# A change to a kernel

A Trainium2 kernel in raw Bass. Each change is traced through the code before it is run; then its result is given, and at the end why.

## The inputs

From the reference program:

~~~python
D_MODEL = 1024
BATCH = 1
SEQ = 512
DEPTH = 2
HEAD_DIM = 64
FOX_HEADS = 8
NSA_HEADS = 8
NSA_KV_HEADS = 2
NSA_GROUP = NSA_HEADS // NSA_KV_HEADS
CMP_BLOCK = 32
CMP_STRIDE = 16
CMP_HIDDEN = 4 * HEAD_DIM
SEL_BLOCK = 64
SEL_TOPK = 16
WINDOW = 512
Q_BLOCK = 128
ROPE_THETA = 500000.0
ROPE_DIM = HEAD_DIM // 4
D_FF = 4 * D_MODEL
RMS_EPS = 1e-6
FORGET_BIAS_INIT = 3.0
FORCE_SCORE = 1e6
NEG_BIG = -1e30
FOX_W = FOX_HEADS * HEAD_DIM
NSA_W = NSA_HEADS * HEAD_DIM
KV_W = NSA_KV_HEADS * HEAD_DIM
SPLITS = (FOX_W, FOX_W, FOX_W, FOX_HEADS, NSA_W, 6 * KV_W, 3 * NSA_HEADS, D_MODEL, D_MODEL)
D_IN = sum(SPLITS)
GRID_W = 64
ROPE_THETA_2 = 10000.0
EPS = 1e-6
PLE_DIM = 256
MLA_HEADS = 8
MLA_Q_LORA = 256
MLA_KV_LORA = 128
MLA_NOPE = 64
MLA_ROPE = 32
MLA_V = 64
GLA_HEADS = 4
GLA_DK = 64
GLA_DV = 128
GLA_GATE_RANK = 16
GLA_GATE_NORM = 16.0
GLA_CHUNK = 64
GQA_HEADS = 16
GQA_KV_HEADS = 4
GQA_HEAD_DIM = 64
N_EXPERTS = 16
EC_CAPACITY_FACTOR = 2
EXPERT_FF = 1024
def setup_inputs(seed=0):
    out = dict(first_inputs(seed))
    for name, value in second_inputs(seed + 1).items():
        if name != "x":
            out[name + "_2"] = value
    return out
def setup_inputs(seed=0):
    import zlib
    import numpy as np
    out = dict(_drawn_inputs(seed))
    spreads = {}
    factors = {'norm_mix': 5.205,
     'b_forget': 3.276,
     'cmp_pos': 8.0,
     'cmp_b1': 8.0,
     'cmp_b2': 6.051,
     'norm_mlp': 3.282,
     'mla_q_norm_2': 8.0,
     'mla_kv_norm_2': 8.0,
     'gla_gate_b_fwd_2': 8.0,
     'gla_gate_w_bwd_2': 3.178,
     'gla_gate_b_bwd_2': 8.0,
     'gla_norm_2': 8.0,
     'gqa_q_norm_2': 8.0,
     'gqa_k_norm_2': 8.0,
     'ple_gate_b_2': 8.0}
    for name, (base, spread) in spreads.items():
        noise = np.random.default_rng([zlib.crc32(name.encode()), seed]).standard_normal(out[name].shape)
        drawn = base * np.exp(spread * noise) if base else spread * noise
        out[name] = __import__('jax').numpy.asarray(drawn.astype(out[name].dtype))
    for name, factor in factors.items():
        out[name] = (out[name] * factor).astype(out[name].dtype)
    return out
~~~

## The kernel

This version passes the check below. Parts that the changes do not touch are left out, as marked.

~~~python
from contextlib import ExitStack, contextmanager
import itertools
import numpy as np
import concourse.bass as bass
from concourse import mybir
F32 = mybir.dt.float32
F32R = mybir.dt.float32r
U32 = mybir.dt.uint32
ALU = mybir.AluOpType
ACT = mybir.ActivationFunctionType
AX = mybir.AxisListType
P = 128
T = 512
TT = T // P
# ... lines 15 to 18 left out
RING = 4
# ... lines 20 to 71 left out
    bank = SEMS.banks[SEMS.now]
# ... lines 73 to 94 left out
class Ring:
    def __init__(self, nc, ctx):
        self.slots = ctx.enter_context(sbuf(nc, "w_ring", [P, RING, SLOT], F32))
        self.sets = [[ctx.enter_context(nc.semaphore(f"w_ready{a}{s}")) for s in range(RING)] for a in range(2)]
# ... lines 99 to 101 left out
    def prefetch(self, eng, tiles, n=RING):
        for s, t in enumerate(tiles[:n]):
            for dst, src in t.load(self.slot(s, t.kc, t.n)):
                eng.dma_start(dst, src).then_inc(self.sets[self.now][s], 16)
# ... lines 106 to 122 left out
def gemm(nc, label, ps, ring, tiles, pre=0, nxt=(), lead=None, also=(), side=None, banks=NB, kept=None):
    rms = lead.rms if lead else None
    n_w = sum(t.kc > 0 for t in tiles)
    ready = ring.sets[ring.now] if n_w else ()
    ring.now ^= n_w > 0
    with ExitStack() as ctx:
# ... lines 129 to 134 left out
        def home(n):
            return whole.index(n) % SPLITS
        def last_in_home(n):
            return whole[whole.index(n) - SPLITS] if whole.index(n) >= SPLITS else None
# ... lines 139 to 144 left out
        landed, per_slot = [], [0] * RING
        for n, t in enumerate(tiles[:n_w]):
            per_slot[n % RING] += 16 * len(t.load(ring.slot(n, t.kc, t.n)))
            landed.append(per_slot[n % RING])
# ... lines 149 to 159 left out
        bank = [k % banks if o.bank is None else o.bank for k, o in enumerate(outs)]
        before = [max((j for j in range(k) if bank[j] == bank[k] and (outs[j].a or outs[j].v)), default=None) for k in range(len(outs))]
        names = "out_done hi_done split evac_a evac_v chain_a chain_v also flipped lead_hi lead_done"
        with stage(nc, label, f"{names} {side.names}" if side else names, clear=ready) as (block, s):
            s.update(done_a=done_a, done_v=done_v)
            @block.sync
            def _(sp):
# ... lines 167 to 185 left out
                for j, t in enumerate(nxt[:RING]):
# ... lines 187 to 189 left out
                    for dst, src in t.load(ring.slot(j, t.kc, t.n)):
                        sp.dma_start(dst, src).then_inc(ring.sets[ring.now][j], 16)
# ... lines 192 to 194 left out
            def _(pe):
# ... lines 196 to 201 left out
                for n, t in enumerate(tiles):
# ... lines 203 to 207 left out
                    for o in outs_of[n]:
# ... lines 209 to 228 left out
                        for j, (lhsT, rhs) in enumerate(o.mm):
                            if k == 0 and n_w and j % 3 == 0 and j // 3 in cuts[:-1]:
                                pe.wait_ge(s.split, cuts.index(j // 3) + 1)
# ... lines 232 to 237 left out
            def _(act):
                chain = Chain(act, s.chain_a)
                def split(n):
                    if n >= n_w:
                        return
                    act.wait_ge(ready[n % RING], landed[n])
# ... lines 244 to 294 left out
                        dve.tensor_tensor(marks.lo[:, m:m + 1], ring.slots[:, n % RING, 0:1], marks.hi[:, m:m + 1].bitcast(F32), ALU.subtract).then_inc(s.split, 1)
                        return
                    used = tiles[n].kc * tiles[n].n
                    at = homes[home(n)]
                    dve.tensor_tensor(at.lo[:, 0:used], ring.slots[:, n % RING, 0:used], at.hi[:, 0:used].bitcast(F32), ALU.subtract).then_inc(s.split, 1)
                def flipped_lo(j0, j1):
                    for j in range(j0, j1):
                        dve.wait_ge(s.lead_hi, j + 1)
                        dve.scalar_tensor_tensor(lead.dst.lo[:, j, :], ps[:, j, :], rms.gain[:, j:j + 1] if rms else 1.0,
                                                 lead.dst.hi[:, j, :].bitcast(F32), ALU.mult, ALU.subtract).then_inc(s.lead_done, 1)
                split(0)
                if lead:
                    flipped_lo(first if n_w and parts > 1 else 0, lead.n)
                if side and LEAD in side.dve:
                    side.dve[LEAD](dve, s)
                for n in range(len(tiles)):
                    for m in ahead_of(n):
                        split(m)
                    for k in range(last[n] - len(outs_of[n]), last[n]):
                        o = outs[k]
                        if side and k in side.dve:
                            side.dve[k](dve, s)
                        if o.v:
                            if o.a:
                                dve.wait_ge(s.evac_a, done_a[k])
                            else:
                                dve.wait_ge(s.out_done, k + 1)
                            o.v(dve, ps[0:o.rows, bank[k], 0:o.cols], Names(chain=chain, s=s, k=k, done_a=done_a, done_v=done_v)).then_inc(s.evac_v, 1)
                if side and len(outs) in side.dve:
                    side.dve[len(outs)](dve, s)
            if side:
                @block.gpsimd
                def _(pool):
                    side.pool(pool, s)
def fm(w, acts, c0, rows, ks, **evac):
    return out(rows, T, [m for j, k in enumerate(ks) for m in products(w[:, j, c0:c0 + rows], acts[:, k, :])], **evac)
def tm(w, acts, i, c0, cols, ks, **evac):
    return out(P, cols, [m for j, k in enumerate(ks) for m in products(acts[:, k, i * P:(i + 1) * P], w[:, j, c0:c0 + cols])], **evac)
def to(dst, eng, scale=1.0, func=ACT.Copy):
    if eng == "A":
        return dict(a=lambda e, p, st: e.activation(dst, p, func, scale=scale))
    return dict(v=lambda e, p, st: e.tensor_scalar(dst, p, scale, None, ALU.mult))
def split_into(nc, label, jobs):
    with stage(nc, label, "hi_done done") as (block, s):
        @block.scalar
        def _(act):
            for src, dst, scale in jobs:
                act.activation(dst.hi, src, ACT.Copy, scale=1.0 if scale is None else scale).then_inc(s.hi_done, 1)
        @block.vector
        def _(dve):
            for n, (src, dst, scale) in enumerate(jobs):
                dve.wait_ge(s.hi_done, n + 1)
                if scale is None:
                    ins = dve.tensor_tensor(dst.lo, src, dst.hi.bitcast(F32), ALU.subtract)
                else:
                    ins = dve.scalar_tensor_tensor(dst.lo, src, scale, dst.hi.bitcast(F32), ALU.mult, ALU.subtract)
                ins.then_inc(s.done, 1)
def flip_into(nc, label, ps, C, jobs):
    with stage(nc, label, "flipped evac_a evac_v") as (block, s):
        @block.tensor
        def _(pe):
            for n, (src, _) in enumerate(jobs):
                if n >= NB:
                    pe.wait_ge(s.evac_v if n % 2 else s.evac_a, (n - NB) // 2 + 1)
                for i in range(TT):
                    mm = pe.transpose(ps[:, n % NB, i * P:(i + 1) * P], src(i), C.ident[:, :])
                mm.then_inc(s.flipped, 1)
        @block.scalar
        def _(act):
            for n, (_, dst) in enumerate(jobs):
                if n % 2 == 0:
                    act.wait_ge(s.flipped, n + 1)
                    act.activation(dst, ps[:, n % NB, :], ACT.Copy).then_inc(s.evac_a, 1)
        @block.vector
        def _(dve):
            for n, (_, dst) in enumerate(jobs):
                if n % 2:
                    dve.wait_ge(s.flipped, n + 1)
                    dve.tensor_copy(dst, ps[:, n % NB, :]).then_inc(s.evac_v, 1)
S_BANK, T_BANK, O_BANK = 0, 4, 6
# ... lines 375 to 381 stand in the diff
    def first_q(kb):
        return kb * P if kind == "causal" else 0
    by_act = [i in (1, 2) for _, i in units]
    def on_act(u):
        return sum(by_act[:u + 1])
    def parts_of(u):
        return 2 if kind == "causal" and units[u][1] == TT - 1 else 1
    def on_dve(u):
        return sum(parts_of(v) for v in range(u + 1) if not by_act[v])
    def closes(g):
        return g == len(groups) - 1 or groups[g + 1].chunk != groups[g].chunk
    chunks_done = [sum(closes(j) for j in range(g + 1)) for g in range(len(groups))]
# ... lines 394 to 404 stand in the diff
            probs = sb("probs", [P, LAG + 1, 2, T])
        probsT = sb("probsT", [P, sets, 2, TT, T])
        top, total, inv = (sb(n, [P, 8, 2]) for n in ("top", "total", "inv"))
        if cmp:
            pc, pcT, c_small = scratch[:, 0:2, :].rearrange("p a (i r n) -> p a i r n", i=TT, r=4), scratch[:, 2:4, :], sb("csmall", [P, 2, 32])
        names = "scored peaked maxed exped inverse normed flipped copied_a copied_v mixed o_hi o_done"
        if cmp:
            names += " sel_made c_scored c_max c_less c_exped c_sum c_inverse c_normed c_flipped c_copied"
        with stage(nc, label, names) as (block, s):
            def landing(g, i):
                n = keys(i)
                src = ps[:, T_BANK:T_BANK + 2, :].rearrange("p b n -> p (b n)")[:, 0:2 * n]
                return probsT[:, g % sets, :, 0:n // P, i * P:(i + 1) * P], src.rearrange("p (a k q) -> p a k q", a=2, q=P)
            def landed(eng, u, parts=None):
                if on_act(u):
                    eng.wait_ge(s.copied_a, on_act(u))
                if on_dve(u):
                    eng.wait_ge(s.copied_v, on_dve(u) - (parts_of(u) - parts if parts else 0))
            @block.sync
            def _(sp):
                ring.prefetch(sp, nxt, 2 if cmp else RING)
            @block.tensor
            def _(pe):
                def scores(u):
                    g, i = units[u]
                    n = keys(i)
                    if u >= 2:
                        pe.wait_ge(s.exped, 2 * (u - 1))
                    banks = [ps[:, S_BANK + 2 * (u % 2) + a, :] for a in range(2)]
                    more = []
                    for a in range(2):
                        if groups[g].bias:
                            more.append((a, *groups[g].bias(a, n), 0, n))
                    for a in range(2):
                        q, k = groups[g].qk(a)
                        mm = pe.matmul(banks[a][:, 0:n], q[:, i * P:(i + 1) * P], k[:, 0:n], start=True, stop=not more)
                    if cmp and u == 0:
                        pe.wait_ge(s.sel_made, 1)
                    for j, (a, lhsT, rhs, lo, hi) in enumerate(more):
                        mm = pe.matmul(banks[a][:, lo:hi], lhsT, rhs, start=False, stop=(j >= len(more) - 2))
                    mm.then_inc(s.scored, 1)
                def flip(u):
                    g, i = units[u]
                    n = keys(i)
                    pe.wait_ge(s.normed, u + 1)
                    if u >= 1:
                        landed(pe, u - 1)
                    flat = ps[:, T_BANK:T_BANK + 2, :].rearrange("p b n -> p (b n)")
                    for a in range(2):
# ... lines 454 to 463 stand in the diff
                            pe.wait_ge(s.o_done, chunks_done[g] - closes(g) - 1)
                        if pieces[g]:
                            r = groups[g].cmp
                            for a in range(2):
# ... lines 468 to 478 stand in the diff
                        pe.matmul(ps[:, 6 + a, :], C.ident_r[:, :], C.cmp_neg[:, :, :].unsqueeze(2).broadcast_to([P, TT, 4, 32]), start=True, stop=False)
                def cmp_scores():
                    for i in range(TT):
                        for pr in range(4):
                            for a in range(2):
                                q, k = cmp.qk(pr, a)
                                c0 = 128 * i + 32 * pr
                                mm = pe.matmul(ps[:, 6 + a, c0:c0 + 32], q[:, i * P:(i + 1) * P], k, start=False, stop=(i == TT - 1 and pr == 3))
                    mm.then_inc(s.c_scored, 1)
                def cmp_flip():
                    pe.wait_ge(s.c_normed, 1)
                    for a in range(2):
                        for i in range(TT):
                            mm = pe.transpose(ps[:, 6 + a, i * P:(i + 1) * P], pc[:, a, i, :, :].rearrange("p r n -> p (r n)"), C.ident[:, :])
                        mm.then_inc(s.c_flipped, 1)
                if cmp:
                    cmp_masks()
                for step in range(nu + LAG + 1 + TT):
                    if cmp and step == C_SCORES:
                        cmp_scores()
                    if step < nu:
# ... lines 500 to 508 stand in the diff
            def _(act):
                def exponentials(u):
                    g, i = units[u]
                    n = keys(i)
                    act.wait_ge(s.maxed, u + 1)
                    if u > LAG:
                        act.wait_ge(s.flipped, u - LAG)
                    if u >= 8:
                        act.wait_ge(s.inverse, u - 7)
                    for a in range(2):
                        act.activation(probs[:, u % (LAG + 1), a, 0:n], ps[:, S_BANK + 2 * (u % 2) + a, 0:n], ACT.Exp,
                                       bias=top[:, u % 8, a:a + 1], accum_out=total[:, u % 8, a:a + 1],
                                       scale=groups[g].sharp(i)[:, a:a + 1] if groups[g].sharp else 1.0 if mask is None else -1.0).then_inc(s.exped, 1)
                def take(u):
                    g, i = units[u]
                    if not by_act[u]:
# ... lines 525 to 531 stand in the diff
                        act.wait_ge(s.mixed, mixed_by[g])
                        act.activation(oT.hi[:, groups[g].chunk, :], ps[:, bank_of(g), :], ACT.Copy).then_inc(s.o_hi, 1)
                for step in range(nu + LAG + 2 + TT):
# ... lines 535 to 543 stand in the diff
                        act.wait_ge(s.c_flipped, 1)
                        act.activation(pcT[:, 0, :], ps[:, 6, :], ACT.Copy).then_inc(s.c_copied, 1)
                    if 0 <= step - LAG < nu:
                        take(step - LAG)
            @block.gpsimd
            def _(pool):
                for u in range(nu):
                    if cmp and u == C_SCORES + 2:
                        pool.wait_ge(s.c_inverse, 1)
                        shape = [P, 32, 32]
                        v = pc[:, :, :, :, :].rearrange("p a i r n -> p (a i r) n")
                        pool.tensor_tensor(v, v, c_small[:, 1, :].unsqueeze(2).broadcast_to(shape), ALU.mult).then_inc(s.c_normed, 1)
                    g, i = units[u]
                    n = keys(i)
                    pool.wait_ge(s.inverse, u + 1)
                    for a in range(2):
                        p = probs[:, u % (LAG + 1), a, 0:n]
                        gate = groups[g].gate(a, i) if groups[g].gate else C.ones[:, 0:1]
                        ins = pool.tensor_scalar(p, p, inv[:, u % 8, a:a + 1], gate, ALU.mult, ALU.mult)
                    ins.then_inc(s.normed, 1)
            @block.vector
            def _(dve):
                def peaks(u):
                    g, i = units[u]
                    dve.wait_ge(s.scored, u + 1)
                    b = S_BANK + 2 * (u % 2)
                    if mask is not None:
                        n = keys(i)
                        for a in range(2):
                            peak = dve.tensor_tensor_reduce(ps[:, b + a, 0:n], ps[:, b + a, 0:n], mask[:, T - n:T], -1.0, -3.0 * NEG,
                                                            ALU.add, ALU.min, top[:, u % 8, a:a + 1])
                        peak.then_inc(s.maxed, 1)
                        return
                    peak = dve.tensor_reduce(top[:, u % 8, :], ps[:, b:b + 2, 0:keys(i)], AX.X, ALU.max, negate=True)
                    if groups[g].sharp:
                        peak.then_inc(s.peaked, 1)
                        dve.wait_ge(s.peaked, u + 1)
                        peak = dve.tensor_tensor(top[:, u % 8, :], top[:, u % 8, :], groups[g].sharp(i), ALU.mult)
                    peak.then_inc(s.maxed, 1)
                def inverses(u):
                    g, i = units[u]
                    dve.wait_ge(s.exped, 2 * (u + 1))
                    if u >= 8:
                        dve.wait_ge(s.normed, u - 7)
                    dve.reciprocal(inv[:, u % 8, :], total[:, u % 8, :]).then_inc(s.inverse, 1)
                def take(u):
                    g, i = units[u]
                    if by_act[u]:
# ... lines 592 to 601 stand in the diff
                        c = groups[g].chunk
                        dve.wait_ge(s.o_hi, chunks_done[g])
                        dve.tensor_tensor(oT.lo[:, c, :], ps[:, bank_of(g), :], oT.hi[:, c, :].bitcast(F32), ALU.subtract).then_inc(s.o_done, 1)
                v = pc[:, :, :, :, :].rearrange("p a i r n -> p (a i r) n") if cmp else None
# ... lines 606 to 614 stand in the diff
                        inverses(step - 1)
                    if cmp and step == C_SCORES:
                        dve.wait_ge(s.c_scored, 1)
                        c_ps = ps[:, 6:8, :].rearrange("p a (j n) -> p (a j) n", n=32)
                        dve.tensor_reduce(c_small[:, 0, :], c_ps, AX.X, ALU.max).then_inc(s.c_max, 1)
                        dve.wait_ge(s.c_max, 1)
                        dve.tensor_tensor(v, c_ps, c_small[:, 0, :].unsqueeze(2).broadcast_to([P, 32, 32]), ALU.subtract).then_inc(s.c_less, 1)
                    if cmp and step == C_SCORES + 2:
                        dve.wait_ge(s.c_exped, 1)
                        dve.tensor_reduce(c_small[:, 0, :], v, AX.X, ALU.add).then_inc(s.c_sum, 1)
                        dve.wait_ge(s.c_sum, 1)
                        dve.reciprocal(c_small[:, 1, :], c_small[:, 0, :]).then_inc(s.c_sum, 1)
                        dve.wait_ge(s.c_sum, 2)
                        r = c_small[:, 1, :].rearrange("p (a i r) -> p a i r", a=2, i=TT)
                        for a in range(2):
                            ins = dve.tensor_tensor(r[:, a], r[:, a], cmp.gate[:, a], ALU.mult)
                        ins.then_inc(s.c_inverse, 1)
                    if cmp and step == C_FLIP:
                        dve.wait_ge(s.c_flipped, 2)
                        dve.tensor_copy(pcT[:, 1, :], ps[:, 7, :]).then_inc(s.c_copied, 1)
                    if 0 <= step - LAG < nu:
                        take(step - LAG)
def log_sigmoid(act, dve_ready, act_chain, z, t):
    act_chain.link(act.activation(t, z, ACT.Abs))
    act_chain.link(act.activation(t, t, ACT.Exp, scale=-1.0))
    act.activation(t, t, ACT.Ln, bias=1.0).then_inc(dve_ready, 1)
def first_tiles(w_in):
    return [tile(DC, 256, lambda slot, n=n: [(slot, W(w_in, DC, COL_QB + 256 * n, 256))], None) for n in range(2)]
def block1_layer(nc, ps, ring, C, x, I, l, pre, nxt):
    with ExitStack() as ctx:
        def sb(name, shape, c=ctx):
            return c.enter_context(sbuf(nc, name, shape, F32))
        w_in = I["w_in"][l]
        sga, sgb = sb("gate_a", [P, DC, T]), sb("gate_b", [P, DC, T])
        h = pair(nc, ctx, "h", [P, DC, T])
        y_tiles, mixed_of, oT_of = mix_tiles(I, l, sga, sgb)
        with ExitStack() as c2:
            kvc, qa = sb("kvc", [P, 4, T], c2), sb("qa", [P, 4, T], c2)
            kc2, vc2 = kvc[:, 0:2, :], kvc[:, 2:4, :]
            negc = c2.enter_context(sbuf(nc, "negc", [P, T], F32R))
            ka, va = (sb(n, [P, 4, T], c2) for n in ("ka", "va"))
            fg, qb = sb("fg", [32, T], c2), sb("qb", [P, 4, T], c2)
            ksd, kwd = (sb(n, [P, 2, T], c2) for n in ("ksd", "kwd"))
            vsw, g = sb("vsw", [P, TT, 256], c2), sb("g", [P, TT, 32], c2)
            later = sb("later", [P, T], c2)
            s8 = HD ** -0.5
            def columns(c0, dst, scale=1.0, j0=0):
                return tile(DC, 256, lambda slot: [(slot, W(w_in, DC, c0, 256))],
                            lambda w: [fm(w, h, 128 * j, P, range(DC), **to(dst[:, j0 + j, :], "AV"[j], scale)) for j in range(2)])
            def by_token(cols, outs):
                return tile(DC, 256, lambda slot: [(slot[:, :, a:a + w], W(w_in, DC, b, w)) for a, b, w in cols],
                            lambda w: [tm(w, h, i, 0, 256, range(DC), **to(outs[:, i, :], "AV"[i % 2])) for i in range(TT)])
            def heads(cols, evacs):
                return tile(DC, 256, lambda slot: [(slot[:, :, 128 * n:128 * n + 128], W(w_in, DC, c, 128)) for n, c in enumerate(cols)],
                            lambda w: [fm(w, h, 128 * n, P, range(DC), **evacs[n]) for n in range(2)])
            def both(dst, ahead):
                def part(e, copy, p):
                    n = 0 if e == "A" else 1
                    copy(dst[0:64, n, :], p[64 * n:64 * n + 64])
                    return copy(dst[64:128, n, 0:T - ahead], p[64 * n:64 * n + 64, ahead:T])
                return dict(a=lambda e, p, st: part("A", lambda o, i: e.activation(o, i, ACT.Copy), p),
                            v=lambda e, p, st: part("V", lambda o, i: e.tensor_copy(o, i), p))
            def gates(dst, c0, j0):
                return tile(DC, 256, lambda slot: [(slot, W(w_in, DC, c0, 256))],
                            lambda w: [fm(w, h, 128 * j, P, range(DC), **to(dst[:, j0 + j, :], "A", 1.0, ACT.Sigmoid)) for j in range(2)])
            narrow = tile(DC, 32, lambda slot: [(slot[:, :, 0:H1], W(w_in, DC, COL_F, H1)), (slot[:, :, H1:32], W(w_in, DC, COL_G, 24))],
                          lambda w: [fm(w, h, 0, 32, range(DC), **to(fg[:, :], "A"))])
            small, small_loads = compress_tables(nc, c2, I, l, (sga[0:1, 6, CMP_HID:2 * CMP_HID], sga[0:1, 7, P:P + CMP_HID]))
            tail = sb("n1_tables", [P, BANK], c2)
            side = prepare_beside(ps, C, I, fg, g, kvc, negc, (qb, ksd, kwd), sga, sgb, tail, small, small_loads)
            tiles = [columns(COL_QB + 256 * n, qb, s8, 2 * n) for n in range(2)]
            tiles += [heads([COL_KS, COL_KW], [both(ksd, 0), both(kwd, 0)])]
            tiles += [narrow, heads([COL_KC, COL_VC], [both(kc2, 1), both(vc2, 1)])]
            tiles += [columns(COL_QA + 256 * n, qa, s8, 2 * n) for n in range(2)]
            tiles += [columns(COL_KA + 256 * n, ka, 1.0, 2 * n) for n in range(2)]
            squeeze = [compressed(I["cmp_w1"][l], n, ps, C, side) for n in range(4)]
            values = [by_token([(0, COL_VA + 256 * n, 256)], va[:, :, 256 * n:256 * n + 256]) for n in range(2)]
            values.append(by_token([(0, COL_VS, 128), (128, COL_VW, 128)], vsw))
            tiles += [squeeze[0], values[0], squeeze[1], values[1], squeeze[2], values[2], squeeze[3]]
            tiles += [gates(dst, COL_GA + 1024 * m + 256 * n, 2 * n) for m, dst in enumerate((sga, sgb)) for n in range(4)]
# ... lines 695 to 699 left out
            with ExitStack() as c3:
# ... lines 701 to 703 left out
                groups = []
                for c in range(4):
                    groups.append(Names(chunk=c, qk=lambda a, c=c: (qa[rows(a), c, :], ka[rows(a), c, :]),
                                        v=lambda a, kb, c=c: va[:, kb, 128 * c + 64 * a:128 * c + 64 * a + 64],
                                        bias=lambda a, n, c=c: (sel[rows(a), 2 * c + a, :], negc[rows(a), 0:n]), gate=None, cmp=None, sharp=None))
                for c in range(4):
                    for b, kk in ((1, ksd), (2, kwd)):
                        groups.append(Names(chunk=4 + c, qk=lambda a, c=c, kk=kk: (qb[rows(a), c, :], kk[rows(a), c // 2, :]),
                                            v=lambda a, kb, c=c, b=b: vsw[:, kb, (b - 1) * 128 + c // 2 * 64:(b - 1) * 128 + c // 2 * 64 + 64],
# ... lines 713 to 716 left out
                attention(nc, "at", ps, C, groups, "causal", h, ring, y_tiles, cmp, kvc, later)
        with ExitStack() as c2:
            mixed = pair(nc, c2, "mixed", [P, DC, T])
            mixed_of.append(mixed)
            oT_of.append(h)
            w_out = residual_tiles(I["w_out"][l], mixed, DC, added(x), needs=lambda q: 8 * q + 7)
# ... lines 723 to 733 left out
def feed_forward(nc, ctx, ps, ring, C, x, w_up, w_down, gain, nxt):
# ... lines 735 to 737 left out
    a11, a_2, mix = pair(nc, ctx, "a11", [P, 4, 256]), pair(nc, ctx, "a_2", [P, 4, T]), pair(nc, ctx, "a_mix", [P, 4, 4, 256])
# ... lines 739 to 744 left out
    ready = ring.sets[ring.now]
# ... lines 746 to 769 left out
    def activations(n, k, i):
# ... lines 771 to 775 left out
        return mix[:, {Y1: S1, X2: S2, Y2: S4, X3: S3}[n], k, at]
    with stage(nc, "mlp", names, clear=ready) as (block, s):
        @block.sync
        def _(sp):
            for m in range(QUARTERS):
                if m:
                    last = m - 1
                    for n, (t, slot) in enumerate(zip(up_of(w_up, m), slots(m))):
# ... lines 784 to 786 left out
                        elif n == 1:
# ... lines 788 to 790 left out
                        elif n == 2:
# ... lines 792 to 802 left out
            for slot, t in enumerate(nxt):
                if slot == 1:
                    sp.wait_ge(s.split, splits(QUARTERS - 1, X4))
                for dst, src in t.load(ring.slot(slot, t.kc, t.n)):
                    sp.dma_start(dst, src).then_inc(ring.sets[ring.now][slot], 16)
# ... lines 808 to 864 left out
        def _(act):
            def hi(m, n):
# ... lines 867 to 869 left out
                elif n in (X1, Z, Y2):
                    act.wait_ge(ready[slot], 16 * (2 * m + 2))
                elif n == Y1:
                    act.wait_ge(s.t1, m + 1)
                elif n == X2:
                    act.wait_ge(s.t2, m + 1)
                elif n == X3:
# ... lines 877 to 891 left out
            def mixed_hi(m, which, k0, n):
                place = {S1: 1, S3: 2, S2: 3, S4: 4}[which]
                act.wait_ge(s.combined, 8 * m + (4 if k0 + n == 4 else 0) + place)
                act.activation(mix.hi[:, which, k0:k0 + n, :], mixed_of(u, which, k0, n), ACT.Copy).then_inc(s.a_hi, 1)
# ... lines 896 to 971 left out
        def _(dve):
# ... lines 973 to 985 left out
            def mixed_lo(m, which, k0, n, place):
                dve.wait_ge(s.a_hi, 14 * m + place)
                dve.tensor_tensor(mix.lo[:, which, k0:k0 + n, :], mixed_of(u, which, k0, n), mix.hi[:, which, k0:k0 + n, :].bitcast(F32), ALU.subtract).then_inc(s.a_lo, 1)
# ... lines 989 to 1138 left out
def mix_tiles(I, l, sga, sgb):
# ... lines 1140 to 1142 left out
    def second(j):
        def v(e, p, st):
            mixed = mixed_of[0]
# ... lines 1146 to 1148 left out
            st.chain.link(e.tensor_copy(mixed.hi[:, j, :], sga[:, j, :]))
            return e.tensor_tensor(mixed.lo[:, j, :], sga[:, j, :], mixed.hi[:, j, :].bitcast(F32), ALU.subtract)
# ... lines 1151 to 1156 left out
def residual_tiles(w, actT, chunks, add, row0=0, needs=None, pairwise=False):
    held, quarters = [], chunks // 4
    def piece(w, c, i, q, **more):
        return out(P, 512, [m for j in range(4) for m in products(actT[:, 4 * q + j, i * P:(i + 1) * P], w[:, j, :])],
                   bank=4 * c + i, first=(q == 0), needs=needs(q) if needs and c == 0 and i == 0 else None, **more)
    def pieces(w, c, q):
# ... lines 1163 to 1170 left out
    return [tile(4, 512, lambda slot, c=c, q=q: [(slot, W(w, 4, 512 * c, 512, row0 + 512 * q))],
                 lambda w, c=c, q=q: pieces(w, c, q)) for c in range(2) for q in range(quarters)]
# ... lines 1173 to 1254 left out
    def row(i, both=True):
# ... lines 1256 to 1454 left out
    side.update(kcmp=kcmp, vcmp=vcmp, h_tm=h_tm, blk=blk, b1=b1)
    return side
def sums_norm(nc, label, ps, C, jobs, add, back, ring=None, nxt=()):
# ... lines 1458 to 1499 left out
def even_beside(nc, ctx, ps, C, I, x, ring, n_split, cq, ckv, cs, gq, gk, lr, og, small, gains, add, back):
# ... lines 1501 to 1514 left out
    landed = 16 * len(tables)
# ... lines 1516 to 1535 left out
    def square_queries(act, s):
        act.wait_ge(s.e_tables, landed)
# ... lines 1538 to 1548 left out
    def sums_and_gates(pe, s):
        pe.wait_ge(s.e_tables, landed)
# ... lines 1551 to 1642 left out
    def mix(*ns):
        def go(dve, s):
            for n in ns:
                c, d = jobs[n]
                dve.wait_ge(s.e_exped, 3 * n + 3)
                if n == 0:
                    dve.wait_ge(s.evac_a, s.done_a[6])
                    dve.wait_ge(s.evac_v, s.done_v[7])
                dve.tensor_tensor(spare[:, n, :], gk[:, c, :], spare[:, n, :], ALU.mult)
                dve.tensor_tensor(qg[d][:, c, :], gq[:, c, :], ex[n % 2][:, 0, :], ALU.mult)
                dve.tensor_tensor(kg[d][:, c, :], gk[:, c, :], ex[n % 2][:, 1, :], ALU.mult).then_inc(s.e_mixed, 1)
        return go
# ... lines 1655 to 1683 left out
    side = beside(names, sp,
# ... lines 1685 to 1687 left out
                  {2: final_norm(0), 3: final_norm(1), 4: final_norm(2), 5: final_norm(3), 7: inverses, 9: scale, 10: logs, 11: scans,
                   13: totals, 14: then(rest_of_chunks, left_over), 16: mix(0), 17: mix(1), 19: mix(2), 20: mix(3),
                   22: keep_v(1), 24: keep_v(3)},
                  pool, {3: load_tables})
    side.update(qg=qg, kg=kg, kut=cum[:, :, :].rearrange("p (c d) t -> p c d t", c=2), dec=dec)
    return side
def gla(nc, ps, ring, C, I, G, v, r, og, nxt):
    nch = T // GC
    with ExitStack() as ctx:
# ... lines 1697 to 1704 left out
        groups = [(i, d) for i in range(TT) for d in range(2)]
        order = [[(n, n + 1) for n in range(nch - 1)], [(n, n - 1) for n in range(nch - 1, 0, -1)]]
        updates = [(step, d) for step in range(nch - 1) for d in range(2)]
        behind = (1, 2, 4, 6, 7, 9, 11, 12)
        with stage(nc, "gs", "small_in zeroed grown updated scored masked mixed out_done squares reduced std inverse scaled silu") as (block, s):
# ... lines 1710 to 1722 left out
            def _(pe):
                def scores(g):
                    i, d = groups[g]
# ... lines 1726 to 1732 left out
                def mix(g):
                    i, d = groups[g]
                    pe.wait_ge(s.masked, g + 1)
                    for h in range(4):
                        mm = pe.matmul(ps[:, O_BANK_G + i, h * P:(h + 1) * P], att[:, d, h % 2, h // 2 * P:(h // 2 + 1) * P],
                                       v[:, i, h * P:(h + 1) * P], start=(h == 0 and d == 0), stop=False, skip_group_check=True)
                    mm.then_inc(s.mixed, 1)
                def states(i):
                    parts = [(n, c, d) for n in (2 * i, 2 * i + 1) for c in range(2) for d in range(2) if (d, n) not in ((0, 0), (1, nch - 1))]
                    for n, c, d in parts:
                        b = (n % 2) * GC
                        mm = pe.matmul(ps[b:b + GC, O_BANK_G + i, c * 256:(c + 1) * 256], qg[d][:, c, n * GC:(n + 1) * GC],
                                       st[:, d, c, n, :], start=False, stop=((n, c, d) == parts[-1]), skip_group_check=True)
                    mm.then_inc(s.out_done, 1)
                for m, (step, d) in enumerate(updates):
                    n, _ = order[d][step]
# ... lines 1749 to 1755 left out
                    if m in behind:
                        scores(behind.index(m))
                        if behind.index(m):
                            mix(behind.index(m) - 1)
                mix(len(groups) - 1)
# ... lines 1761 to 1772 left out
            def _(dve):
                def keep(g):
                    i, d = groups[g]
                    if g == 0:
                        dve.wait_ge(s.zeroed, 1)
                        dve.wait_ge(s.small_in, 16 * 9)
                    dve.wait_ge(s.scored, g + 1)
                    if g >= 2:
                        dve.wait_ge(s.mixed, g - 1)
                    dve.copy_predicated(att[:, d, :, :], mask[:, d, :, :].bitcast(U32),
                                        ps[:, S_BANK_G:S_BANK_G + 2, 0:256]).then_inc(s.masked, 1)
                for m, (step, d) in enumerate(updates):
                    n, to = order[d][step]
# ... lines 1786 to 1794 left out
                    if m in behind:
                        keep(behind.index(m))
# ... lines 1797 to 1813 left out
def mla_tiles(w_uq, w_ukv, cs, late):
# ... lines 1815 to 1828 left out
    def by_part(w, kc, order):
        def load(slot):
            moves = []
            for k in range(kc):
                src, c = w[k * P:(k + 1) * P, :].rearrange("p (h e) -> p h e", h=8), 0
                for a, b in order:
# ... lines 1835 to 1886 left out
def even_mixer(nc, outer, ps, ring, C, I, x, mixT, og, nxt):
    w_in, w_uq, w_ukv = I["w_in_even_2"][0], I["w_uq_2"][0], I["w_ukv_2"][0]
    E = EVEN
    with ExitStack() as ctx:
# ... lines 1891 to 1930 left out
        groups = [Names(chunk=c, qk=lambda a, c=c: (qh[:, 2 * c + a, :], kh[:, 2 * c + a, :]),
                        v=lambda a, kb, c=c: vm[:, kb, HD * (2 * c + a):HD * (2 * c + a) + HD], bias=None, gate=None, cmp=None, sharp=None) for c in range(4)]
        attention(nc, "mla", ps, C, groups, "full", mixT, ring, nxt)
# ... lines 1934 to 1936 left out
def odd_mixer(nc, ps, ring, C, I, x, mixT, nxt):
    w_in = I["w_in_odd_2"][0]
    with ExitStack() as ctx:
# ... lines 1940 to 1964 left out
        groups = [Names(chunk=c, qk=lambda a, c=c: (q[rows(a), c, :], k[rows(a), c // 2, :]),
                        v=lambda a, kb, c=c: v[:, kb, HD * (c // 2):HD * (c // 2) + HD], bias=None, gate=None, cmp=None,
                        sharp=lambda i, c=c: rq[:, i, 2 * c:2 * c + 2]) for c in range(8)]
        attention(nc, "gqa", ps, C, groups, "full", mixT, ring, nxt)
HEAD_BANKS = 4
def heads_beside(nc, ctx, ps, C, I, q, k, rq):
# ... lines 1971 to 1974 left out
    before = [sum(x.shape[1] for x, _ in turning[:n]) for n in range(len(turning) + 1)]
# ... lines 1976 to 1987 left out
    def query(c):
        def a(e, p, st):
            if c >= 4:
                e.wait_ge(st.s.n_summed, 1 + (c - 4) // 2 + 1)
            elif c == 0:
# ... lines 1993 to 2120 left out
    side.update(query=query)
    return side
ROUTE_A, ROUTE_B = 6, 7
def route_beside(nc, ctx, ps, C, x, xT, pt, pT, pb, I, iota, pos, aff_s, E, i):
# ... lines 2125 to 2133 left out
    def sp(sp, s):
# ... lines 2135 to 2139 left out
        for m in range(AHEAD):
            dst = E.front[:, m, :].rearrange("p (k n) -> p k n", k=2)
            sp.dma_start(dst, expert_rows(E.order, RING + m)).then_inc(E.ready[m], 16)
# ... lines 2143 to 2270 left out
def expert_rows(order, n):
    w, q, a = order[n // 8], n // 2 % 4, n % 2
# ... lines 2273 to 2275 left out
def expert_tiles(order):
    return [tile(2, D, lambda slot, n=n: [(slot, expert_rows(order, n))], None) for n in range(RING)]
# ... lines 2278 to 2288 left out
def experts(nc, ps, ring, C, w1, w3, w2, acc, x, iota, pos, aff_s, E, i, gain, bias, pT, w_p, store=None, nxt=()):
    order = (w1, w3, w2)
    quarters = D // 256
    pairs, turns, W2_PAIR = quarters * len(order), NE // 2, 2 * quarters
# ... lines 2293 to 2297 left out
    with ExitStack() as ctx:
# ... lines 2299 to 2309 left out
        ready = ring.sets[ring.now] + E.ready
# ... lines 2311 to 2329 left out
        with stage(nc, f"ex{i}", names, clear=ready) as (block, s):
# ... lines 2331 to 2333 left out
            def _(sp):
                def fetch(it, m):
                    w, q, a = order[m // (2 * quarters)], m // 2 % quarters, m % 2
# ... lines 2337 to 2348 left out
                for j, t in enumerate(nxt[:RING]):
                    sp.wait_ge(s.tiles_done, tiles_done(turns - 1, per - slots + j))
                    for dst, src in t.load(ring.slot(j, t.kc, t.n)):
                        sp.dma_start(dst, src).then_inc(ring.sets[ring.now][j], 16)
# ... lines 2353 to 2372 left out
            def _(pe):
# ... lines 2374 to 2389 left out
                def embed(n):
# ... lines 2391 to 2394 left out
                    elif n == 1:
# ... lines 2396 to 2407 left out
                def turn(it):
                    for m in range(pairs):
# ... lines 2410 to 2434 left out
                        for kk, half in by_half if m == pairs - 1 else sorted(by_half):
                            k = 2 * q + kk
                            for a in range(2):
# ... lines 2438 to 2443 left out
                                elif m == pairs - 1 and kk == 1:
# ... lines 2445 to 2588 left out
def ple_tiles(I, i, xT, pb, C, acc, w_p):
# ... lines 2590 to 2592 left out
        bank = (4 * n + t) % ROUTE_A
# ... lines 2594 to 2596 left out
        return out(P, 512, mm, bank=bank, first=False, **to(acc[0][:, t, cols], "A", 1.0, ACT.Sigmoid))
    def keep(w):
        w_p.append(w)
        return []
    return ([tile(4, 512, lambda slot, n=n, q=q: [(slot, W(I["ple_gate_w_2"][i], 4, 512 * n, 512, 512 * q))],
                  lambda w, n=n, q=q: [gate(w, n, q, t) for t in range(TT)]) for n in range(2) for q in range(2)]
            + [tile(2, D, lambda slot: [(slot, W(I["ple_w_2"][i], 2, 0, D))], keep)])
def block2_layer(nc, ps, ring, C, x, I, i, store, nxt):
# ... lines 2605 to 2618 left out
    with ExitStack() as ctx:
# ... lines 2620 to 2626 left out
        E = Names(front=front, xe=xe, sel_now=sel_now, pos_now=pos_now, aff_now=aff_now,
                  ready=[ctx.enter_context(nc.semaphore(f"ex{i}_ready{n}")) for n in range(AHEAD)], order=[I[n][i] for n in ("w1_2", "w3_2", "w2_2")])
        w_kept, pT = pair(nc, ctx, f"plw{i}", [P, SLOT]), pair(nc, ctx, f"pT{i}", [P, 2, T])
        with ExitStack() as c2:
# ... lines 2631 to 2635 left out
            gemm(nc, f"pl{i}", ps, ring, ple, RING, expert_tiles(E.order),
                 flips(C, lambda i, j: x[:, i, j * P:(j + 1) * P], xT, halves=True), side=side, banks=ROUTE_A, kept=w_kept)
        experts(nc, ps, ring, C, I["w1_2"][i], I["w3_2"][i], I["w2_2"][i], acc, x, iota, pos, aff_s, E, i, I["ln2_g_2"][i], I["ln2_b_2"][i], pT, w_p[0], store, nxt)
def build(nc, I, result, sizes=None):
# ... lines 2640 to 2642 left out
        SEMS.update(banks=[[ctx.enter_context(nc.semaphore(f"stage{a}_{n}")) for n in range(MOST_NAMES)] for a in range(2)], now=0, used=[])
        ps = ctx.enter_context(nc.psum_tensor("ps", [P, NB, BANK], F32))
# ... lines 2645 to 2710 left out
def kernel(**inputs):
# ... lines 2712 to 2718 left out
    aps = {n: nc.dram_tensor(f"in_{n}", a.shape, mybir.dt.from_np(a.dtype), kind="ExternalInput").ap() for n, a in arrays.items()}
    result = nc.dram_tensor("result", (1, T, D), F32, kind="ExternalOutput").ap()
# ... lines 2721 to 2723 left out
~~~

## The check

Each version is built for the chip and then run in the instruction-level simulator with its race detector on. The run must end, and the outputs must be finite and agree with the reference within bounds. A version can fail by a data race, a semaphore race, a deadlock, NaN or inf, wrong values, a read of memory that it has not written, or a refusal by the build. The simulator fills memory that was never written with NaN and refuses most reads of bytes that still belong to an earlier tile.

## Change 1, to the kernel above

~~~diff
--- before.py
+++ after.py
@@ -375,7 +375,8 @@
 LAG = 3
 C_SCORES, C_FLIP = 2, LAG + TT - 1
 def attention(nc, label, ps, C, groups, kind, oT, ring, nxt, cmp=None, scratch=None, mask=None):
-    units = [(g, i) for g in range(len(groups)) for i in range(TT)]
+    order = range(TT - 1, -1, -1) if kind == "causal" else range(TT)
+    units = [(g, i) for g in range(len(groups)) for i in order]
     nu = len(units)
     def keys(i):
         return {"causal": (i + 1) * P, "full": T}[kind]
@@ -394,11 +395,15 @@
     def bank_of(g):
         return O_BANK + (chunks_done[g] - closes(g)) % 2
     pieces = [1 if c and (g == 0 or closes(g - 1)) else 0 for g, c in enumerate(gr.cmp for gr in groups)]
+    early = TT * pieces.index(1) if kind == "causal" else nu
+    def mix_step(u):
+        return u + LAG + (TT if u < early else 3 if u < early + 2 else 2)
+    keep_at = {mix_step(TT * g + TT - 1) + 1: g for g in range(len(groups))}
     mixed_by = [sum(TT + p for p in pieces[:g + 1]) for g in range(len(groups))]
     with ExitStack() as ctx:
         def sb(name, shape):
             return ctx.enter_context(sbuf(nc, f"{label}_{name}", shape, F32))
-        sets = 1 if kind == "causal" else 2
+        sets = 2
         if cmp:
             probs = ring.slots[:, 2:4, :].rearrange("p a (b c n) -> p (a b) c n", b=2, c=2)
         else:
@@ -454,10 +459,15 @@
                         for kb in range(n // P):
                             mm = pe.transpose(flat[:, a * n + kb * P:a * n + (kb + 1) * P], probs[:, u % (LAG + 1), a, kb * P:(kb + 1) * P], C.ident[:, :])
                     mm.then_inc(s.flipped, 1)
-                def mix(g, kb):
-                    opens = g == 0 or closes(g - 1)
-                    if kb == 0:
-                        landed(pe, TT * g + TT - 1, 1)
+                def mix(u):
+                    g = u // TT
+                    kb = u % TT if u < early else units[u][1]
+                    opens, starts = g == 0 or closes(g - 1), u % TT == 0
+                    if u >= early:
+                        landed(pe, u, 1)
+                    elif starts:
+                        landed(pe, TT * g + TT - 1)
+                    if starts:
                         if cmp and g == 0:
                             pe.wait_ge(s.c_copied, 2)
                         if opens and chunks_done[g] - closes(g) > 1:
@@ -468,11 +478,9 @@
                                 mm = pe.matmul(ps[64 * a:64 * a + 64, bank_of(g), :], cmp.v[r, :], pcT[r, a, :], start=True, stop=False)
                             mm.then_inc(s.mixed, 1)
                     q0 = first_q(kb)
-                    if parts_of(TT * g + TT - 1) > 1 and kb == TT // 2:
-                        landed(pe, TT * g + TT - 1)
                     for a in range(2):
                         mm = pe.matmul(ps[64 * a:64 * a + 64, bank_of(g), q0:T], groups[g].v(a, kb), probsT[:, g % sets, a, kb, q0:T],
-                                       start=(opens and kb == 0 and not pieces[g]), stop=(closes(g) and kb == TT - 1))
+                                       start=(opens and starts and not pieces[g]), stop=(closes(g) and u % TT == TT - 1))
                     mm.then_inc(s.mixed, 1)
                 def cmp_masks():
                     for a in range(2):
@@ -500,9 +508,9 @@
                         scores(step)
                     if cmp and step == C_FLIP:
                         cmp_flip()
-                    u = step - LAG - 1 - (TT - 1)
-                    if 0 <= u < nu:
-                        mix(u // TT, u % TT)
+                    for u in range(nu):
+                        if mix_step(u) == step:
+                            mix(u)
                     if 0 <= step - LAG < nu:
                         flip(step - LAG)
             @block.scalar
@@ -525,7 +533,7 @@
                         return
                     act.wait_ge(s.flipped, u + 1)
                     if g >= sets:
-                        act.wait_ge(s.mixed, mixed_by[g - 1] - (TT - 1 - i) if kind == "causal" else mixed_by[g - 2])
+                        act.wait_ge(s.mixed, mixed_by[g - 2])
                     act.activation(*landing(g, i), ACT.Copy).then_inc(s.copied_a, 1)
                 def keep(g):
                     if closes(g):
@@ -535,9 +543,8 @@
                     if cmp and step == C_SCORES + 1:
                         act.wait_ge(s.c_less, 1)
                         act.activation(pc[:, :, :, :, :], pc[:, :, :, :, :], ACT.Exp).then_inc(s.c_exped, 1)
-                    u = step - LAG - 2 - (TT - 1)
-                    if u >= 0 and u % TT == TT - 1:
-                        keep(u // TT)
+                    if step in keep_at:
+                        keep(keep_at[step])
                     if step < nu:
                         exponentials(step)
                     if cmp and step == C_FLIP:
@@ -592,10 +599,10 @@
                         return
                     dve.wait_ge(s.flipped, u + 1)
                     if g >= sets:
-                        dve.wait_ge(s.mixed, mixed_by[g - 1] - (TT - 1 - i) if kind == "causal" else mixed_by[g - 2])
+                        dve.wait_ge(s.mixed, mixed_by[g - 2])
                     dst, src = landing(g, i)
                     step = keys(i) // P // parts_of(u)
-                    for k in range(0, keys(i) // P, step):
+                    for k in range(keys(i) // P - step, -1, -step):
                         dve.tensor_copy(dst[:, :, k:k + step, :], src[:, :, k:k + step, :]).then_inc(s.copied_v, 1)
                 def keep(g):
                     if closes(g):
@@ -606,9 +613,8 @@
                 for step in range(nu + LAG + 2 + TT):
                     if cmp and step == 0:
                         dve.tensor_copy(cmp.sel[:, :, :], C.heads.unsqueeze(2).broadcast_to([P, H1, P])).then_inc(s.sel_made, 1)
-                    u = step - LAG - 2 - (TT - 1)
-                    if u >= 0 and u % TT == TT - 1:
-                        keep(u // TT)
+                    if step in keep_at:
+                        keep(keep_at[step])
                     if step < nu:
                         peaks(step)
                     if 1 <= step <= nu:
~~~

### Trace

1. Hunks in order.
 - `order`/`units`: causal query blocks run 3,2,1,0.
 - `early`, `mix_step`, `keep_at`: new schedule for `mix` and `keep`.
 - `sets = 2`: causal `probsT` doubles.
 - PE `mix(u)`: new `g`, `kb`, `opens`, `starts` and `landed` waits (`copied_a`, `copied_v`). Output stays in banks 6/7.
 - The mid-group `landed` goes, and `start`/`stop` follow `u % TT`.
 - PE, ACT and DVE loops use the tables.
 - ACT/DVE `take`: the wait becomes `mixed_by[g - 2]`, and the DVE part order is reversed.

2. Units. Block 1 has 12 groups, so `nu` = 48. Groups 0-3 have `cmp=None`. The `cmp` value of later groups is left out, but `pieces` can only be 1 at an opening group (4, 6, 8, 10). With group 4 carrying one, `early` = 4*4 = 16. For "full", `early = nu` and `pieces.index(1)` is not evaluated; `mix_step` = u+7 and keep = last mix step + 1, exactly the old formulas.

3. Mix steps, causal. u=0 gives 7, u=15 gives 22, u=16 gives 22, u=17 gives 23, u=18 gives 23, u=47 gives 52. Two units share steps 22 and 23, and `for u in range(nu)` issues them in order. The PE loop runs to step 55. `keep_at` keys are 11, 15, 19, 23, 25, 29, ..., 53: distinct, inside `range(57)`. No mix or keep is lost.

4. Does a late mix read probabilities not yet written? For u=16, `kb` = 3 and `q0` = 384, so only query block 3, key block 3 is read. `landed(pe, 16, 1)` waits `copied_v` for `on_dve(16) - 1`, the first part of that unit. DVE now copies with `range(2, -1, -2)`: k=2 first, giving key blocks 2 and 3. The block needed is in the first part. For u=17, `kb` = 2 reads queries 2 and 3; `parts_of(17)` is 1, so the wait covers both parts of unit 16 and the ACT copy of unit 17. u=18 reads queries 1-3, and u=19 reads 0-3, each after its own unit. Closed by `if u >= early: landed(pe, u, 1)`.

5. Early groups: for u=0, `landed(pe, 3)` waits `on_act(3)` = 2 and `on_dve(3)` = 2+1 = 3. These are all increments of group 0, so key blocks 0-3 may be read in any order. The removed mid-group wait protected a half-landed last unit; the full wait at `starts` replaces it.

6. Does the reversed accumulation lose columns? In an early group kb=0 starts over columns 0:512 with `start`. In a late opening group kb=3 covers only 384:512; opening the bank there would leave 0:384 stale. However, `pieces[g]` issues `cmp.v` matmuls with `start=True` over the whole bank first, and the mix then has `start` false. Trainium skill, PSUM: a first_mm matmul clears bits and sets those it writes, and later matmuls add where the bit is set. Halves `64*a` occupy different quadrants. The closing group ends with kb=0 over 0:512 and `stop`. The numbers agree, provided the omitted line gives `cmp` to each opening NSA group, as `early` itself supposes.

7. Reuse of a `probsT` set. Unit 8 (group 2, set 0) waits `mixed_by[0]` = 4. Group 6 waits `mixed_by[4]` = 16+5 = 21, counting the piece. Mixes are issued in u order, and matmuls complete in program order, so the count covers every reader of that set. Groups 4 and 5 wait 12 and 16. No write can overtake a reader.

8. Transpose banks 4/5: `flip(u)` still calls `landed(pe, u - 1)` without `parts`, so both parts of a 3-block unit are out before overwrite. For i=2, n=384, the transposes start at multiples of 128, so none crosses a bank. Scores still wait `exped` 2*(u-1), and `maxed` comes before the exponentials, so banks 0-3 keep their order.

9. Output banks. g=4 opens chunk 4 in bank 6 and waits `o_done` 3, covering chunk 2. PE meets this at step 22, while keep(2) is at step 19. g=6 waits 4 at step 29, with keep(3) at 23. g=8 waits 5 at step 37, with keep(5) at 29. ACT reads and then DVE reads through `o_hi`, so they never share the bank unordered.

10. Deadlock. ACT keep(5) at step 29 waits for mix(23), which PE issues at step 28. PE step 28 needs `exped` of unit 26, ACT step 26, and its step-27 flip(24) needs the copy of unit 23, issued at step 26. All precede. At step 22 mix(15) needs copies issued at step 18, and mix(16) needs the copy at step 19. Takes at step u+3 wait on mixes two groups back: unit 24 at step 27 wants mix(19), PE step 24. No cycle appears.

11. Masks and first reads. Unit 0 now has n=512; `mask[:, T - n:T]` puts its last 128 columns on the diagonal block for any i. `probs` is written over 0:n before Pool reads 0:n. Bias uses `negc[.., 0:n]` and `sel`, with `sel_made` waited at u=0. cmp scores use banks 6/7 and are copied out before mix(0), which waits `c_copied` 2. Order of i does not matter to gates.

12. Space. `probsT` goes from 16384 to 32768 bytes per partition. Visible live bytes: gates 32768, h pair 32768, kvc 8192, qa 8192, negc 2048, ka+va 16384, fg 2048, qb 8192, ksd+kwd 8192, vsw 4096, g 512, later 2048, tail 2048, ring with 2048-word slots 32768, x 16384. These add to 176640. With `probsT` this is 209408, against about 212992 usable by the Trainium skill's SBUF page (224 KiB less 16 KiB), leaving 3584. Top/total/inv take 192 and `csmall` 256, leaving 3136.

13. What else must fit? `sel` spans 8x128 words, 4096 bytes; if it owns its space, the total passes that limit. Its allocation, the constants and the tables are left out, so whether it aliases another buffer cannot be seen, nor the exact reserve. The total cannot be completed. The danger is real but not established by printed lines.

14. Weighing. No printed line shows a race, stale read or cycle. The riskiest new access, u=16 reading a half-landed unit, is closed by the reversed `range(keys(i) // P - step, -1, -step)` with `landed(pe, u, 1)`. The one open fault is a refusal for SBUF space. The forecast is a pass, with that refusal as the main alternative.

Verdict before the run: it passes the check (chance of passing: 69 in 100).

### Result

The version passed the check. It also gave the right result on a Trainium2 chip.

## Why change 1 passed

A near version failed with a data race:

~~~text
PsumBankConflict: PSUM bank conflict (core 0): Activation READ(ps) and the earlier PE WRITE(ps) both use PSUM bank 6, partitions 0-31, and nothing orders them: the earlier instruction is PE instruction #1292 and engine Activation is only synchronized with PE instructions through #1291.
Prior Instruction I-2085 :  PE Matmult wait:S[stage0_8]>=3 out=[dt.float32@ps_set+3072:[[4096, 64], [1, 512]]] in=[dt.float32@at_probsT_37_set:[[8192, 128], [1, 512]], dt.float32@va_18_set:[[2048, 128], [1, 64]]] start_tensor_calc=False stop_tensor_calc=True tile_size=(128, 64) tile_position=(0, 0) 
[cut]
~~~

From that version to this one:

~~~diff
--- before.py
+++ after.py
@@ -390,7 +390,4 @@
     def on_dve(u):
         return sum(parts_of(v) for v in range(u + 1) if not by_act[v])
-    def mix_step(u):
-        return u + (LAG + 2 if kind == "causal" and u >= TT else LAG + TT)
-    keep_at = {mix_step(TT * g + TT - 1) + 1: g for g in range(len(groups))}
     def closes(g):
         return g == len(groups) - 1 or groups[g + 1].chunk != groups[g].chunk
@@ -399,4 +396,8 @@
         return O_BANK + (chunks_done[g] - closes(g)) % 2
     pieces = [1 if c and (g == 0 or closes(g - 1)) else 0 for g, c in enumerate(gr.cmp for gr in groups)]
+    early = TT * pieces.index(1) if kind == "causal" else nu
+    def mix_step(u):
+        return u + LAG + (TT if u < early else 3 if u < early + 2 else 2)
+    keep_at = {mix_step(TT * g + TT - 1) + 1: g for g in range(len(groups))}
     mixed_by = [sum(TT + p for p in pieces[:g + 1]) for g in range(len(groups))]
     with ExitStack() as ctx:
@@ -461,7 +462,7 @@
                 def mix(u):
                     g = u // TT
-                    kb = units[u][1] if kind == "causal" else u % TT
+                    kb = u % TT if u < early else units[u][1]
                     opens, starts = g == 0 or closes(g - 1), u % TT == 0
-                    if kind == "causal":
+                    if u >= early:
                         landed(pe, u, 1)
                     elif starts:
@@ -480,5 +481,5 @@
                     for a in range(2):
                         mm = pe.matmul(ps[64 * a:64 * a + 64, bank_of(g), q0:T], groups[g].v(a, kb), probsT[:, g % sets, a, kb, q0:T],
-                                       start=(opens and starts and not pieces[g]), stop=(closes(g) and u % TT == TT - 1), skip_group_check=True)
+                                       start=(opens and starts and not pieces[g]), stop=(closes(g) and u % TT == TT - 1))
                     mm.then_inc(s.mixed, 1)
                 def cmp_masks():
~~~

`s.mixed` is a bare count. `keep` waits `mixed_by[g]` and `take` waits `mixed_by[g - 2]`, so both are sound only if no mix of a later group issues before the last mix of an earlier group. Issue in unit order ensures that. This rule comes from the code.

The near version used `u + (LAG + 2 if kind == "causal" and u >= TT else LAG + TT)`. That puts u=2 and u=4 at step 9, and u=3 at step 10. With the printed PE loop, the order is 0, 1, 2, 4, 3, so mix(4) raises `mixed` to 4 before mix(3) issues.

The message fits. Its matmul waits `S[stage0_8]>=3`, which is `copied_v` at `on_dve(3)` = 3. It writes 512 columns of bank 6 with stop set, so it is mix(3), a=0, PE #1292. Activation is ordered only through #1291. That is likely the last matmul of `scores(10)`, which PE issues just before mix(3) at step 10, and which ACT has followed through `maxed` in `exponentials(10)`; mix(4)'s matmuls lie further back, before flip(6). The reader is likely keep(0), satisfied at 4; the message prints no ACT instruction.

Here `TT if u < early else 3 if u < early + 2 else 2` gives 22, 22, 23, 23, 24 for u=15 to 19. The steps never decrease, and `for u in range(nu)` orders the ties. Reads of half-landed units are covered by `landed(pe, u, 1)` and by DVE copying key blocks 2 and 3 first.

The trace in hindsight. The forecast was right. Step 3 decided it with monotone mix steps and ties issued in order; step 7 used that order for the counts.

Step 6 is false in "would leave 0:384 stale". By the Trainium skill's PSUM page, a first_mm matmul clears the bits of the whole bank in the quadrants it writes. The kb=2, 1 and 0 matmuls would then overwrite 256:384, 128:256 and 0:128 on first touch.

Step 8 misnames the unit copied in two parts: `parts_of` gives 2 only for i=3, which has four key blocks. A unit with three key blocks (i=2) is copied by ACT in one piece. The wait it describes is still right.

Step 14 ranked u=16's read as riskiest, but the near run broke on mix order.

Steps 2 and 6 rested on the left-out `cmp` values. Steps 12 and 13 rested on left-out allocations. The pass settles the space doubt: the build fits, though the exact total stays unknown.

To carry over. When a schedule table moves some units earlier and consumers wait on one cumulative semaphore, list the issue steps across each boundary and check that they never decrease. Otherwise a later unit's increment can satisfy an earlier unit's wait.
